# Attention value-product PSUM placement, background modulation DMA queues and the background work plan

A Trainium2 kernel in Tile, reviewed for correctness before it was run.

## The reference

~~~python
import math
import jax, jax.numpy as jnp
from jax import lax
import numpy as np
D_MODEL = 1024
BATCH = 1
SEQ = 256
DEPTH = 2
N_MIXERS = 2
N_HEADS = 8
HEAD_DIM = D_MODEL // N_HEADS
DIFF_HALF = HEAD_DIM // 2
MOBA_BLOCK = 256
MOBA_TOPK = 3
Q_BLOCK = 128
D_FF = -(-8 * D_MODEL // (3 * 256)) * 256
N_BUCKETS = 32
MAX_EXACT = N_BUCKETS // 2
MAX_DISTANCE = 2048
N_MOBA_LAYERS = (DEPTH + 1) // 2
N_DIFF_LAYERS = DEPTH // 2
RMS_EPS = 1e-6
NEG_INF = -1e30
def rms_norm(x, g):
    x32 = x.astype(jnp.float32)
    y = x32 * lax.rsqrt(jnp.mean(x32 * x32, axis=-1, keepdims=True) + RMS_EPS)
    return (y * g.astype(jnp.float32)).astype(x.dtype)
def t5_bucket(rel):
    n = jnp.maximum(rel, 0)
    nf = jnp.maximum(n, 1).astype(jnp.float32)
    large = MAX_EXACT + (jnp.log(nf / MAX_EXACT) / math.log(MAX_DISTANCE / MAX_EXACT)
                         * (N_BUCKETS - MAX_EXACT)).astype(jnp.int32)
    large = jnp.minimum(large, N_BUCKETS - 1)
    return jnp.where(n < MAX_EXACT, n, large)
def moba_attention(h, w_qkv, w_o, rel_table):
    B, S, _ = h.shape
    pad = (-S) % MOBA_BLOCK
    s_pad = S + pad
    nb = s_pad // MOBA_BLOCK
    nq = s_pad // Q_BLOCK
    k_sel_n = min(MOBA_TOPK, nb)
    q, k, v = jnp.split(h @ w_qkv, 3, axis=-1)
    def heads(t):
        t = t.reshape(B, S, N_HEADS, HEAD_DIM).transpose(0, 2, 1, 3)
        return jnp.pad(t, ((0, 0), (0, 0), (0, pad), (0, 0)))
    q = heads(q) * (HEAD_DIM ** -0.5)
    k, v = heads(k), heads(v)
    k_blk = k.reshape(B, N_HEADS, nb, MOBA_BLOCK, HEAD_DIM)
    v_blk = v.reshape(B, N_HEADS, nb, MOBA_BLOCK, HEAD_DIM)
    k_mean = jnp.mean(k_blk, axis=3)
    q_blocks = q.reshape(B, N_HEADS, nq, Q_BLOCK, HEAD_DIM).transpose(2, 0, 1, 3, 4)
    b_idx = jnp.arange(B)[:, None, None, None]
    h_idx = jnp.arange(N_HEADS)[None, :, None, None]
    table_t = rel_table.T
    def one_block(args):
        qb, qi = args
        q_pos = qi * Q_BLOCK + jnp.arange(Q_BLOCK)
        own = qi // (MOBA_BLOCK // Q_BLOCK)
        gate = jnp.einsum('bhqd,bhnd->bhqn', qb, k_mean).astype(jnp.float32)
        gate = jnp.where(jnp.arange(nb) < own, gate, NEG_INF)
        _, sel = lax.top_k(gate, k_sel_n)
        slot_valid = jnp.repeat(jnp.arange(k_sel_n) < own, MOBA_BLOCK)
        k_sel = k_blk[b_idx, h_idx, sel].reshape(B, N_HEADS, Q_BLOCK, k_sel_n * MOBA_BLOCK, HEAD_DIM)
        v_sel = v_blk[b_idx, h_idx, sel].reshape(B, N_HEADS, Q_BLOCK, k_sel_n * MOBA_BLOCK, HEAD_DIM)
        k_pos_sel = (sel[..., None] * MOBA_BLOCK + jnp.arange(MOBA_BLOCK)).reshape(
            B, N_HEADS, Q_BLOCK, k_sel_n * MOBA_BLOCK)
        bias_sel = table_t[h_idx, t5_bucket(q_pos[None, None, :, None] - k_pos_sel)]
        s_sel = jnp.einsum('bhqd,bhqkd->bhqk', qb, k_sel).astype(jnp.float32) + bias_sel.astype(jnp.float32)
        s_sel = jnp.where(slot_valid, s_sel, NEG_INF)
        k_own = lax.dynamic_slice_in_dim(k, own * MOBA_BLOCK, MOBA_BLOCK, axis=2)
        v_own = lax.dynamic_slice_in_dim(v, own * MOBA_BLOCK, MOBA_BLOCK, axis=2)
        k_pos_own = own * MOBA_BLOCK + jnp.arange(MOBA_BLOCK)
        rel_own = q_pos[:, None] - k_pos_own[None, :]
        bias_own = jnp.moveaxis(rel_table[t5_bucket(rel_own)], -1, 0)
        s_own = jnp.einsum('bhqd,bhkd->bhqk', qb, k_own).astype(jnp.float32) + bias_own[None].astype(jnp.float32)
        s_own = jnp.where(rel_own >= 0, s_own, NEG_INF)
        p = jax.nn.softmax(jnp.concatenate([s_sel, s_own], axis=-1), axis=-1).astype(v.dtype)
        n_sel = k_sel_n * MOBA_BLOCK
        return (jnp.einsum('bhqk,bhqkd->bhqd', p[..., :n_sel], v_sel)
                + jnp.einsum('bhqk,bhkd->bhqd', p[..., n_sel:], v_own))
    o = lax.map(one_block, (q_blocks, jnp.arange(nq)))
    o = o.transpose(1, 0, 3, 2, 4).reshape(B, s_pad, D_MODEL)[:, :S]
    return o @ w_o
def diff_attention(h, w_qkv, w_o, lam, subln_g, rel_table, layer_idx):
    B, S, _ = h.shape
    nq = S // Q_BLOCK
    lambda_init = 0.8 - 0.6 * math.exp(-0.3 * layer_idx)
    q, k, v = jnp.split(h @ w_qkv, 3, axis=-1)
    q = q.reshape(B, S, N_HEADS, 2, DIFF_HALF).transpose(0, 2, 3, 1, 4) * (DIFF_HALF ** -0.5)
    k = k.reshape(B, S, N_HEADS, 2, DIFF_HALF).transpose(0, 2, 3, 1, 4)
    v = v.reshape(B, S, N_HEADS, HEAD_DIM).transpose(0, 2, 1, 3)
    lam32 = lam.astype(jnp.float32)
    lam_full = (jnp.exp(jnp.sum(lam32[0] * lam32[1])) - jnp.exp(jnp.sum(lam32[2] * lam32[3]))
                + lambda_init)
    q_blocks = q.reshape(B, N_HEADS, 2, nq, Q_BLOCK, DIFF_HALF).transpose(3, 0, 1, 2, 4, 5)
    k_pos = jnp.arange(S)
    def one_block(args):
        qb, qi = args
        q_pos = qi * Q_BLOCK + jnp.arange(Q_BLOCK)
        rel = q_pos[:, None] - k_pos[None, :]
        bias = jnp.moveaxis(rel_table[t5_bucket(rel)], -1, 0)
        s = jnp.einsum('bhcqd,bhckd->bhcqk', qb, k).astype(jnp.float32) + bias[None, :, None].astype(jnp.float32)
        s = jnp.where(rel >= 0, s, NEG_INF)
        p = jax.nn.softmax(s, axis=-1)
        a = p[:, :, 0] - lam_full * p[:, :, 1]
        return jnp.einsum('bhqk,bhkd->bhqd', a.astype(v.dtype), v)
    o = lax.map(one_block, (q_blocks, jnp.arange(nq)))
    o = o.transpose(1, 2, 0, 3, 4).reshape(B, N_HEADS, S, HEAD_DIM)
    o = rms_norm(o, subln_g) * (1.0 - lambda_init)
    o = o.transpose(0, 2, 1, 3).reshape(B, S, D_MODEL)
    return o @ w_o
def swiglu(h, w_in, w_out):
    g, u = jnp.split(h @ w_in, 2, axis=-1)
    return (jax.nn.silu(g) * u) @ w_out
def first_inputs(seed: int = 0) -> dict:
    key = jax.random.key(seed)
    ks = jax.random.split(key, 16)
    f32 = jnp.float32
    D = D_MODEL
    return {
        "x": jax.random.normal(ks[0], (BATCH, SEQ, D), f32),
        "c": jax.random.normal(ks[1], (BATCH, D), f32),
        "rel_bias": 0.5 * jax.random.normal(ks[2], (N_BUCKETS, N_HEADS), f32),
        "ada_w": jax.random.normal(ks[3], (DEPTH, D, 6 * D), f32) * D ** -0.5,
        "ada_b": 0.01 * jax.random.normal(ks[4], (DEPTH, 6 * D), f32),
        "norm_g": 1.0 + 0.1 * jax.random.normal(ks[5], (DEPTH, 4, D), f32),
        "moba_w_qkv": jax.random.normal(ks[6], (N_MOBA_LAYERS, D, 3 * D), f32) * D ** -0.5,
        "moba_w_o": jax.random.normal(ks[7], (N_MOBA_LAYERS, D, D), f32) * D ** -0.5,
        "diff_w_qkv": jax.random.normal(ks[8], (N_DIFF_LAYERS, D, 3 * D), f32) * D ** -0.5,
        "diff_w_o": jax.random.normal(ks[9], (N_DIFF_LAYERS, D, D), f32) * D ** -0.5,
        "diff_lambda": 0.1 * jax.random.normal(ks[10], (N_DIFF_LAYERS, 4, DIFF_HALF), f32),
        "diff_subln_g": 1.0 + 0.1 * jax.random.normal(ks[11], (N_DIFF_LAYERS, HEAD_DIM), f32),
        "ffn_w_in": jax.random.normal(ks[12], (DEPTH, D, 2 * D_FF), f32) * D ** -0.5,
        "ffn_w_out": jax.random.normal(ks[13], (DEPTH, D_FF, D), f32) * D_FF ** -0.5,
    }
def first_block(x, c, rel_bias, ada_w, ada_b, norm_g, moba_w_qkv, moba_w_o, diff_w_qkv, diff_w_o,
              diff_lambda, diff_subln_g, ffn_w_in, ffn_w_out):
    c_act = jax.nn.silu(c)
    for i in range(DEPTH):
        mod = (c_act @ ada_w[i] + ada_b[i])[:, None, :]
        sh_a, sc_a, g_a, sh_f, sc_f, g_f = jnp.split(mod, 6, axis=-1)
        h = rms_norm(x, norm_g[i, 0]) * (1.0 + sc_a) + sh_a
        if i % N_MIXERS == 0:
            y = moba_attention(h, moba_w_qkv[i // 2], moba_w_o[i // 2], rel_bias)
        else:
            y = diff_attention(h, diff_w_qkv[i // 2], diff_w_o[i // 2], diff_lambda[i // 2],
                               diff_subln_g[i // 2], rel_bias, i)
        x = x + g_a * rms_norm(y, norm_g[i, 1])
        h = rms_norm(x, norm_g[i, 2]) * (1.0 + sc_f) + sh_f
        x = x + g_f * rms_norm(swiglu(h, ffn_w_in[i], ffn_w_out[i]), norm_g[i, 3])
    return x
DEPTH_2 = 1
N_MIXERS_2 = 3
CONF_CONV_WIDTH = 31
POOL_WINDOWS = (2, 4, 8, 16)
POOL_GROUPS = len(POOL_WINDOWS)
POOL_GROUP_DIM = D_MODEL // POOL_GROUPS
SHORT_CONV_WIDTH = 3
FFN_CONV_WIDTH = 3
D_FF_2 = 2816
LN_EPS = 1e-5
N_A = (DEPTH_2 + N_MIXERS_2 - 1) // N_MIXERS_2
N_B = (DEPTH_2 + N_MIXERS_2 - 2) // N_MIXERS_2
N_C = (DEPTH_2 + N_MIXERS_2 - 3) // N_MIXERS_2
def rmsnorm(x, g):
    x32 = x.astype(jnp.float32)
    y = x32 * lax.rsqrt(jnp.mean(x32 * x32, axis=-1, keepdims=True) + RMS_EPS)
    return y.astype(x.dtype) * g
def layernorm(x, g, b):
    x32 = x.astype(jnp.float32)
    mu = jnp.mean(x32, axis=-1, keepdims=True)
    var = jnp.mean(jnp.square(x32 - mu), axis=-1, keepdims=True)
    y = (x32 - mu) * lax.rsqrt(var + LN_EPS)
    return y.astype(x.dtype) * g + b
def causal_dwconv(x, w):
    k, ch = w.shape
    return lax.conv_general_dilated(
        x, w[:, None, :].astype(x.dtype), window_strides=(1,), padding=[(k - 1, 0)],
        dimension_numbers=("NWC", "WIO", "NWC"), feature_group_count=ch)
def conformer_conv_module(h, w1, b1, dw_w, dw_b, ln_g, ln_b, w2, b2):
    u = h @ w1 + b1
    a, gt = jnp.split(u, 2, axis=-1)
    u = a * jax.nn.sigmoid(gt)
    u = causal_dwconv(u, dw_w) + dw_b
    u = jax.nn.silu(layernorm(u, ln_g, ln_b))
    return u @ w2 + b2
def pooling_mixer(h, group_w, group_b, ch_scale):
    bsz, t_len, d = h.shape
    h32 = h.astype(jnp.float32)
    cs = jnp.cumsum(h32, axis=1)
    pos = jnp.arange(1, t_len + 1, dtype=jnp.float32)[None, :, None]
    means = []
    for g, w in enumerate(POOL_WINDOWS):
        csg = cs[..., g * POOL_GROUP_DIM:(g + 1) * POOL_GROUP_DIM]
        prev = jnp.pad(csg, ((0, 0), (w, 0), (0, 0)))[:, :t_len]
        means.append((csg - prev) / jnp.minimum(pos, float(w)))
    pooled = (jnp.concatenate(means, axis=-1) - h32).astype(h.dtype)
    pooled = pooled.reshape(bsz, t_len, POOL_GROUPS, POOL_GROUP_DIM)
    mixed = jnp.einsum("btgc,gcd->btgd", pooled, group_w).reshape(bsz, t_len, d)
    return (mixed + group_b) * ch_scale
def short_conv_mixer(h, w_in, w_conv, w_out):
    bcx = h @ w_in
    gb, gc, v = jnp.split(bcx, 3, axis=-1)
    return (gb * causal_dwconv(gc * v, w_conv)) @ w_out
def conv_ffn(h, w_up, dw_w, dw_b, w_down):
    u = causal_dwconv(h @ w_up, dw_w) + dw_b
    gt, v = jnp.split(u, 2, axis=-1)
    return (jax.nn.silu(gt) * v) @ w_down
def second_inputs(seed: int = 0) -> dict:
    key = jax.random.key(seed)
    ks = iter(jax.random.split(key, 40))
    d, f = D_MODEL, D_FF_2
    def nrm(shape, scale):
        return scale * jax.random.normal(next(ks), shape, jnp.float32)
    def gain(shape):
        return 1.0 + nrm(shape, 0.05)
    return {
        "x": nrm((BATCH, SEQ, d), 1.0),
        "c": nrm((BATCH, d), 1.0),
        "mod_w": nrm((DEPTH_2, d, 6 * d), 0.5 * d ** -0.5),
        "mod_b": nrm((DEPTH_2, 6 * d), 0.02),
        "norm_pre_mix": gain((DEPTH_2, d)),
        "norm_post_mix": gain((DEPTH_2, d)),
        "norm_pre_ffn": gain((DEPTH_2, d)),
        "norm_post_ffn": gain((DEPTH_2, d)),
        "a_pw1_w": nrm((N_A, d, 2 * d), d ** -0.5),
        "a_pw1_b": nrm((N_A, 2 * d), 0.02),
        "a_dw_w": nrm((N_A, CONF_CONV_WIDTH, d), CONF_CONV_WIDTH ** -0.5),
        "a_dw_b": nrm((N_A, d), 0.02),
        "a_ln_g": gain((N_A, d)),
        "a_ln_b": nrm((N_A, d), 0.02),
        "a_pw2_w": nrm((N_A, d, d), d ** -0.5),
        "a_pw2_b": nrm((N_A, d), 0.02),
        "b_group_w": nrm((N_B, POOL_GROUPS, POOL_GROUP_DIM, POOL_GROUP_DIM), POOL_GROUP_DIM ** -0.5),
        "b_group_b": nrm((N_B, d), 0.02),
        "b_scale": gain((N_B, d)),
        "c_in_w": nrm((N_C, d, 3 * d), d ** -0.5),
        "c_conv_w": nrm((N_C, SHORT_CONV_WIDTH, d), SHORT_CONV_WIDTH ** -0.5),
        "c_out_w": nrm((N_C, d, d), d ** -0.5),
        "f_up_w": nrm((DEPTH_2, d, 2 * f), d ** -0.5),
        "f_dw_w": nrm((DEPTH_2, FFN_CONV_WIDTH, 2 * f), FFN_CONV_WIDTH ** -0.5),
        "f_dw_b": nrm((DEPTH_2, 2 * f), 0.02),
        "f_down_w": nrm((DEPTH_2, f, d), f ** -0.5),
    }
def second_block(x, c, mod_w, mod_b, norm_pre_mix, norm_post_mix, norm_pre_ffn, norm_post_ffn,
              a_pw1_w, a_pw1_b, a_dw_w, a_dw_b, a_ln_g, a_ln_b, a_pw2_w, a_pw2_b,
              b_group_w, b_group_b, b_scale,
              c_in_w, c_conv_w, c_out_w,
              f_up_w, f_dw_w, f_dw_b, f_down_w):
    c_act = jax.nn.silu(c)
    for i in range(DEPTH_2):
        mod = c_act @ mod_w[i] + mod_b[i]
        sh_m, sc_m, gt_m, sh_f, sc_f, gt_f = [m[:, None, :] for m in jnp.split(mod, 6, axis=-1)]
        h = rmsnorm(x, norm_pre_mix[i]) * (1.0 + sc_m) + sh_m
        kind, slot = i % N_MIXERS_2, i // N_MIXERS_2
        if kind == 0:
            y = conformer_conv_module(h, a_pw1_w[slot], a_pw1_b[slot], a_dw_w[slot], a_dw_b[slot],
                                      a_ln_g[slot], a_ln_b[slot], a_pw2_w[slot], a_pw2_b[slot])
        elif kind == 1:
            y = pooling_mixer(h, b_group_w[slot], b_group_b[slot], b_scale[slot])
        else:
            y = short_conv_mixer(h, c_in_w[slot], c_conv_w[slot], c_out_w[slot])
        x = x + gt_m * rmsnorm(y, norm_post_mix[i])
        h = rmsnorm(x, norm_pre_ffn[i]) * (1.0 + sc_f) + sh_f
        y = conv_ffn(h, f_up_w[i], f_dw_w[i], f_dw_b[i], f_down_w[i])
        x = x + gt_f * rmsnorm(y, norm_post_ffn[i])
    return x
def setup_inputs(seed=0):
    out = dict(first_inputs(seed))
    for name, value in second_inputs(seed + 1).items():
        if name != "x":
            out[name + "_2"] = value
    return out
def reference(
    x, c, rel_bias, ada_w, ada_b, norm_g, moba_w_qkv, moba_w_o, diff_w_qkv, diff_w_o,
    diff_lambda, diff_subln_g, ffn_w_in, ffn_w_out, c_2, mod_w_2, mod_b_2, norm_pre_mix_2,
    norm_post_mix_2, norm_pre_ffn_2, norm_post_ffn_2, a_pw1_w_2, a_pw1_b_2, a_dw_w_2, a_dw_b_2,
    a_ln_g_2, a_ln_b_2, a_pw2_w_2, a_pw2_b_2, b_group_w_2, b_group_b_2, b_scale_2, c_in_w_2,
    c_conv_w_2, c_out_w_2, f_up_w_2, f_dw_w_2, f_dw_b_2, f_down_w_2,
):
    x = first_block(
        x, c, rel_bias, ada_w, ada_b, norm_g, moba_w_qkv, moba_w_o, diff_w_qkv, diff_w_o,
        diff_lambda, diff_subln_g, ffn_w_in, ffn_w_out,
    )
    return second_block(
        x, c_2, mod_w_2, mod_b_2, norm_pre_mix_2, norm_post_mix_2, norm_pre_ffn_2,
        norm_post_ffn_2, a_pw1_w_2, a_pw1_b_2, a_dw_w_2, a_dw_b_2, a_ln_g_2, a_ln_b_2,
        a_pw2_w_2, a_pw2_b_2, b_group_w_2, b_group_b_2, b_scale_2, c_in_w_2, c_conv_w_2,
        c_out_w_2, f_up_w_2, f_dw_w_2, f_dw_b_2, f_down_w_2,
    )
_drawn_inputs = setup_inputs
def setup_inputs(seed=0):
    import zlib
    import numpy as np
    out = dict(_drawn_inputs(seed))
    spreads = {}
    factors = {'mod_b_2': 2.814,
     'norm_pre_mix_2': 5.671,
     'norm_post_mix_2': 6.04,
     'norm_pre_ffn_2': 4.676,
     'norm_post_ffn_2': 6.213,
     'a_pw1_b_2': 8.0,
     'a_dw_b_2': 7.641,
     'a_ln_g_2': 5.156,
     'a_ln_b_2': 8.0,
     'a_pw2_b_2': 8.0,
     'f_dw_b_2': 8.0}
    for name, (base, spread) in spreads.items():
        noise = np.random.default_rng([zlib.crc32(name.encode()), seed]).standard_normal(out[name].shape)
        drawn = base * np.exp(spread * noise) if base else spread * noise
        out[name] = __import__('jax').numpy.asarray(drawn.astype(out[name].dtype))
    for name, factor in factors.items():
        out[name] = (out[name] * factor).astype(out[name].dtype)
    return out
~~~

## The kernel before

This version passed the check below.

Parts that the change does not touch are left out, as marked.

~~~python
import math
from contextlib import ExitStack, nullcontext
import numpy as np
import concourse.bass as bass
import concourse.tile as tile
from concourse import mybir
from concourse.masks import make_identity
from concourse._compat import with_exitstack
F32 = mybir.dt.float32
F32R = mybir.dt.float32r
AF = mybir.ActivationFunctionType
ALU = mybir.AluOpType
PSUM = bass.MemoryType.PSUM
DRAM = bass.MemoryType.DRAM
P = 128
S = 256
D = 1024
NH = 8
DH = 128
FF = 2816
NK = D // P
EPS = 1e-6
LN_EPS = 1e-5
CW = 31
N_BUCKETS = 32
MAX_DISTANCE = 2048
BIG = 1e30
DVE_TILES = 2
PE_TILES = tuple(range(DVE_TILES, D // P))
UW = S + CW
TURN = (10, 11)
# ... lines 32 to 41 left out
def net(ctx: ExitStack, tc: tile.TileContext, a, out):
    nc = tc.nc
    def pool(name, bufs, **kw):
        return ctx.enter_context(tc.tile_pool(name=name, bufs=bufs, **kw))
# ... lines 46 to 52 left out
    big = pool("big", 1)
    acc = pool("acc", 4, space=PSUM)
    up = pool("up", 2, space=PSUM)
    tr = pool("tr", 2, space=PSUM)
    dram = pool("dram", 1, space=DRAM)
    newest = {}
    spare = ["v", "oh", "ol"]
    def load(parts):
        if spare:
            raw = big.tile([P, 2048], F32, name="raw0", tag=spare.pop())
        else:
            raw = rawp.tile([P, 2048], F32, name="raw")
        for dst, src in parts(raw):
            nc.sync.dma_start(dst, src)
        return raw
    def parked(*tags):
        rooms = []
        for tag in tags:
            if tag == "q":
                for _ in range(2):
                    t = two.tile([P, 1024], F32R, name="park", tag=tag)
                    rooms.append(t)
            else:
                t = big.tile([P, 2, 1024], F32R, name="park", tag=tag)
                rooms += [t[:, 0, :], t[:, 1, :]]
        return rooms
    def split(raw, blocks=False, rooms=None, after=None):
        pieces = []
        for j in range(2):
# ... lines 82 to 84 left out
            else:
                h = hlp.tile([P, 1024], F32R, name="h")
                l = hlp.tile([P, 1024], F32R, name="l")
# ... lines 88 to 109 left out
                    for i, c in enumerate(cols)]
        return parts
    def half_split(raw, rooms=None):
        return [tuple(t.rearrange("p (k n) -> p k n", k=2) for t in hl) for hl in split(raw, rooms=rooms)]
    def half_unit(w, q, cols, rooms=None):
        return half_split(load(half_parts(w, q, cols)), rooms=rooms)
    later = []
    def mm3(ps, lh, ll, rh, rl, start, stop):
        nc.tensor.matmul(ps, lh, rh, start=start, stop=False, skip_group_check=True)
        nc.tensor.matmul(ps, lh, rl, start=False, stop=False, skip_group_check=True)
        last = nc.tensor.matmul(ps, ll, rh, start=False, stop=stop, skip_group_check=True).ins
        for job in later:
            job[0] -= 1
        while later and later[0][0] <= 0:
            with tc.issue_after(last):
                later.pop(0)[1]()
    def flush():
        while later:
            later.pop(0)[1]()
    ident = one.tile([P, P], F32, name="ident")
    make_identity(nc, ident)
    ones32 = one.tile([P, 32], F32, name="ones32")
    nc.vector.memset(ones32, 1.0)
    mhalf = one.tile([P, 2], F32, name="mhalf")
    nc.gpsimd.memset(mhalf, -0.5)
    x = one.tile([P, 2, D], F32, name="x")
    def silu_vec(src, name, queue):
        c = one.tile([P, 8], F32, name=name + "_v")
        queue.dma_start(c, src.rearrange("(p k) -> p k", p=P))
        cs = one.tile([P, 8], F32, name=name + "_s")
        return cs, lambda: nc.scalar.activation(cs, c, AF.Silu)
    c1, make = silu_vec(a["c"][0], "c1", nc.sync)
    make()
    c2, make_c2 = silu_vec(a["c_2"][0], "c2", nc.gpsimd)
    def halves(t):
        return [t[:, 0:512], t[:, 512:1024]]
    def bcast(vec):
        return bass.AP(tensor=vec.tensor, offset=vec.offset, ap=[[0, P], [1, D]])
    def bcast_coef(vec):
        t = coef.tile([P, D], F32, name="coef")
        nc.sync.dma_start(t, bcast(vec))
        return t
    scratch = dram.tile([18, D], F32, name="scratch")
    bquad = one.tile([P, 256], F32, name="bquad")
    gquad = one.tile([P, 256], F32, name="gquad")
    for t in (bquad, gquad):
        nc.gpsimd.memset(t, 0.0)
    def load_quad(vec, t, queue=nc.sync):
        queue.dma_start(t.rearrange("(g r) n -> g r n", r=32)[:, 0, :], vec.rearrange("(g n) -> g n", g=4))
        return t
    def mod_load(w, j, r):
        src = w[:, j * D:j * D + D].rearrange("(p k) n -> p k n", k=8)[:, 2 * r:2 * r + 2, :]
        return load(lambda raw: [(raw.rearrange("p (k n) -> p k n", k=2), src)])
    def mod_sum(w, j, c):
        t = None
        for r in range(4):
            raw = mod_load(w, j, r)
            for kk in range(2):
                k = 2 * r + kk
                src = raw[:, 1024 * kk:1024 * kk + 1024]
                if k == 0:
                    t = one.tile([P, D], F32, name="gemv")
                with tc.issue_after(newest["split"]):
                    if k == 0:
                        nc.vector.tensor_scalar(t, src, c[:, 0:1], None, op0=ALU.mult)
                    else:
                        nc.vector.scalar_tensor_tensor(t, src, c[:, k:k + 1], t, op0=ALU.mult, op1=ALU.add)
            yield t if r == 3 else None
    def mod_finish(row, j, g, slot):
        if g is not None:
            gq = load_quad(g, gquad)
            if j % 3 == 1:
                nc.vector.scalar_tensor_tensor(row, row, 1.0, gq, op0=ALU.add, op1=ALU.mult)
            else:
                nc.vector.tensor_mul(row, row, gq)
        nc.sync.dma_start(scratch[slot].rearrange("(g n) -> g n", g=4),
                          row.rearrange("(g r) n -> g r n", r=32)[:, 0, :])
    def mod_vector(w, b, j, g, slot, c):
        bq = load_quad(b[j * D:j * D + D], bquad)
        for t in mod_sum(w, j, c):
            if t is None:
                yield
        ps = tr.tile([P, 512], F32, name="tr")
        for q in range(4):
            nc.tensor.matmul(ps[32 * q:32 * q + 32, 0:256], ones32, t[:, 256 * q:256 * q + 256],
                             start=True, stop=True, tile_position=(0, 32 * q), skip_group_check=True)
        row = work.tile([P, 256], F32, name="row", tag="w")
        nc.vector.tensor_add(row, ps[:, 0:256], bq)
        mod_finish(row, j, g, slot)
        done.add(slot)
        yield
    jobs = []
    for layer in range(3):
        if layer < 2:
            w, b, c = a["ada_w"][layer], a["ada_b"][layer], c1
            gains = [a["norm_g"][layer, i] for i in range(4)]
        else:
            w, b, c = a["mod_w_2"][0], a["mod_b_2"][0], c2
            gains = [a[n][0] for n in ("norm_pre_mix_2", "norm_post_mix_2", "norm_pre_ffn_2", "norm_post_ffn_2")]
        g_of = {0: None, 1: gains[0], 2: gains[1], 3: None, 4: gains[2], 5: gains[3]}
        for j in (1, 0, 2, 4, 3, 5):
            jobs.append((w, b, j, g_of[j], layer * 6 + j, c))
    done = set()
    def background():
        for job in jobs[2:]:
            w, b, j, g, slot, c = job
            yield from mod_vector(w, b, j, g, slot, c)
    bg = background()
    plan = {"left": 0, "slots": 0, "skip": 0}
    def bg_plan(steps, slots, skip=0):
        plan.update(left=steps, slots=slots, skip=skip)
    def bg_step():
        if plan["skip"]:
            plan["skip"] -= 1
            return
        if plan["slots"] <= 0:
            return
        n = -(-plan["left"] // plan["slots"])
        plan["slots"] -= 1
        plan["left"] -= n
        for _ in range(n):
            next(bg, None)
    def fetch(layer, j):
        slot = layer * 6 + j
        while slot not in done:
            next(bg)
        return bcast_coef(scratch[slot])
    def first_columns():
        rows = work.tile([24, P], F32, name="rowsm", tag="w")
# ... lines 239 to 241 left out
        ps = tr.tile([P, 512], F32, name="tr")
        nc.tensor.transpose(ps[:, 0:24], rows, ident[:24, :24])
        col = one.tile([P, 3, 8], F32, name="mcol")
# ... lines 245 to 247 left out
    def first_rows():
        for h in range(2):
            nc.sync.dma_start(x[:, h, :], a["x"][0, h * P:h * P + P, :])
        for h in range(2):
            ss = small.tile([P, 2], F32, name="ss")
# ... lines 253 to 256 left out
            for n in range(2):
                t = two.tile([P, 512], F32, name="hn")
                nc.vector.tensor_scalar(t, src[n], r, None, op0=ALU.mult)
                ps = tr.tile([P, 512], F32, name="tr")
# ... lines 261 to 265 left out
    def first_load(t):
        w = jobs[0][0]
        tiles = []
        for i in range(4):
            m = rawp.tile([P, 2, 2, 512], F32, name="raw")
            for n, j in enumerate((1, 0)):
                nc.sync.dma_start(m[:, :, n], w[:, j * D + 512 * t:j * D + 512 * t + 512].rearrange(
                    "(p r) n -> p r n", r=8)[:, 2 * i:2 * i + 2, :])
            tiles.append(m)
        return tiles
    def first_tiles(T, t, rows, col):
        c = jobs[0][5]
        g = one.tile([P, 2, 2, 256], F32, name="fgem", tag="gemv")
        if t == 0:
            ps = tr.tile([P, 512], F32, name="tr")
# ... lines 281 to 287 left out
            ps = tr.tile([P, 512], F32, name="tr")
# ... lines 289 to 291 left out
        else:
# ... lines 293 to 298 left out
            ps = tr.tile([P, 512], F32, name="tr")
# ... lines 300 to 304 left out
        m = small.tile([P, 2, 4], F32, name="fcols")
# ... lines 306 to 309 left out
        for b in range(4):
            k = k0 + b
            v = work.tile([P, S], F32, name="fv", tag="w")
# ... lines 313 to 315 left out
    def first_project(w):
        T = new_T("t")
        col = first_columns()
        turned = first_rows()
        vals = [[acc.tile([P, 512], F32, name="acc") for _ in range(2)] for _ in range(2)]
        qk = [up.tile([P, 512], F32, name="up") for _ in range(2)]
# ... lines 322 to 361 left out
    nb = big.tile([P, NH, S], F32, name="nb")
    def bias_tiles():
        st = hlp.tile([P, 1024], F32, name="stage", tag="h")
        hot, tab, u, flip = st[0:N_BUCKETS, 0:384], st[0:N_BUCKETS, 384:392], st[0:NH, 400:784], st[:, 800:928]
        nc.gpsimd.dma_start(tab, a["rel_bias"])
        nc.gpsimd.dma_start(hot, a["hot"])
        nc.gpsimd.dma_start(flip, a["flip"])
        ps = tr.tile([P, 512], F32, name="tr")
        nc.tensor.matmul(ps[:NH, 0:384], tab, hot, start=True, stop=True)
        nc.vector.tensor_scalar(u, ps[:NH, 0:384], -1.0, None, op0=ALU.mult)
        nc.vector.memset(u[:, 256:384], BIG)
        d = dram.tile([NH, 384], F32, name="biasrows")
        nc.gpsimd.dma_start(d, u)
        tps = []
        for i in range(2):
            tp = hlp.tile([P, 1024], F32, name="toep", tag="l")
            nc.gpsimd.dma_start(tp.rearrange("p (h n) -> p h n", h=4),
                                bass.AP(tensor=d.tensor, offset=d.offset + 4 * 384 * i,
                                        ap=[[1, P], [384, 4], [1, S]]))
            tps.append(tp)
        yield
        for i, tp in enumerate(tps):
            for j in range(2):
                ps = tr.tile([P, 512], F32, name="tr")
                nc.tensor.matmul(ps, flip, tp[:, 512 * j:512 * j + 512], start=True, stop=True)
                nc.scalar.activation(nb[:, 4 * i + 2 * j:4 * i + 2 * j + 2, :].rearrange("p h n -> p (h n)"), ps,
                                     AF.Copy)
        yield
    lam_init = 0.8 - 0.6 * math.exp(-0.3 * 1)
    nlam = one.tile([P, 1], F32, name="nlam")
    def lam_col():
        v = a["diff_lambda"][0]
        t = work.tile([P, 4, 64], F32, name="lamv", tag="w")
        nc.gpsimd.dma_start(t, bass.AP(tensor=v.tensor, offset=v.offset, ap=[[0, P], [64, 4], [1, 64]]))
        e = small.tile([P, 2], F32, name="lame")
        j = work.tile([P, 64], F32, name="lamj", tag="w")
# ... lines 398 to 400 left out
        ex = small.tile([P, 2], F32, name="lamx")
        nc.scalar.activation(ex, e, AF.Exp)
        df = small.tile([P, 1], F32, name="lamd")
        nc.vector.tensor_sub(df, ex[:, 1:2], ex[:, 0:1])
        nc.vector.tensor_scalar(nlam, df, -lam_init, None, op0=ALU.add)
    vcol = one.tile([P, 41], F32, name="vcol")
    fcol = one.tile([P, 4, 44], F32, name="fcol")
    dcol = one.tile([P, DVE_TILES, CW], F32, name="dcol")
    def columns():
        r1 = two.tile([41, P], F32, name="rowsa", tag="kk")
        at = 0
        for v, n in ((a["a_pw1_b_2"][0], 16), (a["a_dw_b_2"][0], 8), (a["a_ln_g_2"][0], 8),
                     (a["a_ln_b_2"][0], 8), (a["diff_subln_g"][0], 1)):
            nc.sync.dma_start(r1[at:at + n, :], v.rearrange("(k p) -> k p", p=P))
            at += n
        ps = tr.tile([P, 512], F32, name="tr")
# ... lines 417 to 419 left out
        for i in range(4):
            rf = two.tile([44, P], F32, name="rowsf", tag="kk")
            v = a["f_dw_b_2"][0] if i == 3 else a["f_dw_w_2"][0, i]
            nc.sync.dma_start(rf, v.rearrange("(k p) -> k p", p=P))
            ps = tr.tile([P, 512], F32, name="tr")
            nc.tensor.transpose(ps[:, :44], rf, ident[:44, :44])
            nc.vector.tensor_copy(fcol[:, i, :], ps[:, :44])
        rd = two.tile([CW, DVE_TILES * P], F32, name="rowsd", tag="kk")
        nc.sync.dma_start(rd, a["a_dw_w_2"][0, :, 0:DVE_TILES * P])
        ps = tr.tile([P, 512], F32, name="tr")
        for t in range(DVE_TILES):
            nc.tensor.transpose(ps[:, t * CW:t * CW + CW], rd[:, t * P:t * P + P], ident[:CW, :CW])
        nc.vector.tensor_copy(dcol.rearrange("p t k -> p (t k)"), ps[:, :DVE_TILES * CW])
    sel = one.tile([P, 32], F32, name="sel")
    taps = one.tile([P, 8, 32], F32, name="taps")
    conv_lhs = {}
    def conv_taps():
# ... lines 437 to 440 left out
        for i in range(2):
            r = work.tile([P, 4, 32], F32, name="tapr", tag="w")
            if i == 1:
                nc.vector.memset(r[96:128, 3, :], 0.0)
            for q in range(4):
                m = 4 * i + q
                n = min(4, CW - 4 * m)
                nc.sync.dma_start(r[32 * q:32 * q + 32, 0:n, :],
                                  bass.AP(tensor=w.tensor, offset=w.offset + 4 * m * D, ap=[[32, 32], [D, n], [1, 32]]))
            ps = tr.tile([P, 512], F32, name="tr")
            nc.tensor.transpose(ps[:, 0:P], r.rearrange("p j c -> p (j c)"), ident)
            nc.vector.tensor_copy(taps[:, 4 * i:4 * i + 4, :].rearrange("p m t -> p (m t)"), ps[:, 0:P])
    def conv_weights(ts):
        for t in ts:
            i = PE_TILES.index(t)
            if i < 4:
                if i % 2 == 0:
                    base = big.tile([P, 2, 8, 4, 32], F32, name="dwl", tag=("oh", "ol")[i // 2])
                d = base[:, i % 2]
            elif i == 4:
                d = one.tile([P, 8, 4, 32], F32, name="dwl4", tag="gemv")
            else:
                d = coef.tile([P, 8, 4, 32], F32, name="dwl5", tag="coef")
# ... lines 464 to 468 left out
    def squares(ss, i, src):
        junk = one.tile([P, 512], mybir.dt.bfloat16, name="junk")
        nc.scalar.activation(junk, src, AF.Square, scale=1.0 / 32, accum_out=ss[:, i:i + 1])
    def rstd_of(ss):
        v = small.tile([P, 1], F32, name="var")
        nc.gpsimd.tensor_scalar(v, ss[:, 0:1], ss[:, 1:2], EPS, op0=ALU.add, op1=ALU.add)
        r = small.tile([P, 1], F32, name="rstd")
        nc.gpsimd.tensor_tensor(r, v, mhalf[:, 0:1], op=ALU.pow)
        return r
    def scaled(src, by, tag="hn"):
        ss = small.tile([P, 2], F32, name="ss")
        ts = []
        for n in range(2):
            squares(ss, n, src[n])
            t = two.tile([P, 512], F32, name="hn", tag=tag)
# ... lines 484 to 492 left out
    def new_T(name):
        th = big.tile([P, NK, S], F32R, name=name + "h")
        tl = big.tile([P, NK, S], F32R, name=name + "l")
        return th, tl
    def norm_T(h, scale, shift, T):
# ... lines 498 to 500 left out
        def turn(n, t):
            ps = tr.tile([P, 512], F32, name="tr")
# ... lines 503 to 520 left out
    def project(T, w, c0, tags=(), between=None, early=0):
        ps = [[acc.tile([P, 512], F32, name="acc") for _ in range(2)] for _ in range(2)]
        units = []
        for u in range(4):
# ... lines 525 to 531 left out
            if between and u < 3:
                between(u)
        yield 0, ps[0]
        for n in range(2):
            for u in range(early, 4):
                rows_matmul(ps[1], T, units[u], 2 * u, 1, NK, (n,))
        yield 1, ps[1]
    def cols_matmul(ps, T, unit, between=None):
        for b, (wh, wl) in enumerate(unit):
# ... lines 541 to 544 left out
    def lead(T, w, cols, count):
        units, tiles = [], []
        def half(j, h):
            ps = up.tile([P, 512], F32, name="up")
# ... lines 549 to 554 left out
        for j in range(count):
            units.append([pc for q in range(2) for pc in half_unit(
                w, q, [c + 256 * j for c in cols], parked("v", "nb") if j == q == 0 else None)])
            t = two.tile([P, 2, 512], F32, name="led", tag="q")
            tiles.append(t)
            half(j, 0)
        for j in range(count):
            half(j, 1)
            for b in range(2):
                ps = tr.tile([P, 512], F32, name="tr")
                for i in range(2):
                    for h in range(2):
                        c0 = 256 * i + 128 * b
                        nc.tensor.transpose(ps[:, 256 * i + 128 * h:256 * i + 128 * h + 128],
                                            tiles[j][:, h, c0:c0 + 128], ident)
                yield ps.rearrange("p (b n) -> p b n", b=2)
    def col_blocks(T, w, cols, n, count=2):
        yield from lead(T, w, cols, count)
        for j in range(count, n // 2):
            units = [cols_unit(w, c + 256 * j) for c in cols]
            for b in range(2):
                ps = up.tile([P, 512], F32, name="up")
                pv = ps.rearrange("p (b n) -> p b n", b=2)
                cols_matmul(pv, T, [u[b] for u in units])
                yield pv
    def block(diff, i, blk, q, kk, v, T):
        n = blk + 1
        nk = P * n
        qs = slice(blk * P, blk * P + P)
        nc2 = 2 if diff else 1
        ps = [up.tile([P, 512], F32, name="up") for _ in range(nc2)]
        mn = small.tile([P, nc2, 2], F32, name="mn")
        sm = small.tile([P, nc2, 2], F32, name="sm")
        for b in range(2):
            for c in range(nc2):
                rows = slice(64 * c, 64 * c + 64) if diff else slice(0, P)
                nc.tensor.matmul(ps[c][:, 256 * b:256 * b + nk], q[rows, b, qs], kk[rows, b, 0:nk], start=True,
                                 stop=True, skip_group_check=True)
        e = {}
        for b in range(2):
            for c in range(nc2):
                s = e[b, c] = work.tile([P, nk], F32, name="sc", tag="w")
                nc.vector.tensor_tensor_reduce(out=s, in0=ps[c][:, 256 * b:256 * b + nk],
                                               in1=nb[:, 2 * i + b, S - nk:], scale=1.0, scalar=3.0e38,
                                               op0=ALU.add, op1=ALU.min, accum_out=mn[:, c, b:b + 1])
                nc.scalar.activation(s, s, AF.Exp, bias=mn[:, c, b:b + 1], scale=-1.0, accum_out=sm[:, c, b:b + 1])
        r = small.tile([P, nc2, 2], F32, name="rs")
        nc.vector.reciprocal(r, sm)
        if diff:
            rl = small.tile([P, 2], F32, name="rl")
            nc.vector.scalar_tensor_tensor(rl, r[:, 1, :], nlam, sm[:, 0, :], op0=ALU.mult, op1=ALU.mult)
        for b in range(2):
            if diff:
                nc.vector.scalar_tensor_tensor(e[b, 0], e[b, 1], rl[:, b:b + 1], e[b, 0], op0=ALU.mult, op1=ALU.add)
            else:
                nc.vector.tensor_scalar(e[b, 0], e[b, 0], r[:, 0, b:b + 1], None, op0=ALU.mult)
        if i < 3:
            yield
        yield
        pt = tr.tile([P, 512], F32, name="tr")
        for b in range(2):
            for k in range(n):
                nc.tensor.transpose(pt[:, (n * b + k) * P:(n * b + k) * P + P], e[b, 0][:, k * P:k * P + P], ident)
        et = two.tile([P, 2, n, P], F32, name="et", tag="hn")
        nc.scalar.activation(et.rearrange("p b k n -> p (b k n)"), pt[:, 0:2 * nk], AF.Copy)
        yield
        po = tr.tile([P, 512], F32, name="tr")
        for b in range(2):
            vs = slice((2 * i + b) * DH, (2 * i + b) * DH + DH)
            for k in range(n):
                lr = (v[:, k, vs], et[:, b, k, :])
                nc.tensor.matmul(po[:, b * P:b * P + P], *(lr[::-1] if diff else lr), start=k == 0, stop=k == blk,
                                 skip_group_check=True)
        pv, pn = (po[:, j:j + 256].rearrange("p (b n) -> p b n", b=2) for j in (0, 256))
        dst = [t[:, 2 * i:2 * i + 2, qs] for t in T]
        if not diff:
            nc.scalar.activation(dst[0], pv, AF.Copy)
            nc.vector.tensor_sub(dst[1], pv, dst[0].bitcast(F32))
            return
        ss = small.tile([P, 2], F32, name="oss")
        junk = one.tile([P, 512], mybir.dt.bfloat16, name="junk")
        for b in range(2):
            nc.scalar.activation(junk[:, 0:128], pv[:, b, :], AF.Square, scale=r[:, 0, b:b + 1],
                                 accum_out=ss[:, b:b + 1])
        var = small.tile([P, 2], F32, name="ovar")
        nc.gpsimd.tensor_scalar(var, ss, 1.0 / DH, EPS, op0=ALU.mult, op1=ALU.add)
        rn = small.tile([P, 2], F32, name="orstd")
        nc.gpsimd.tensor_tensor(rn, var, mhalf, op=ALU.pow)
        o = work.tile([P, 2, P], F32, name="on", tag="w")
        for b in range(2):
            nc.vector.tensor_scalar(o[:, b, :], pv[:, b, :], r[:, 0, b:b + 1], rn[:, b:b + 1], op0=ALU.mult,
                                    op1=ALU.mult)
        yield
        for b in range(2):
            nc.tensor.transpose(pn[:, b, :], o[:, b, :], ident)
        nc.scalar.activation(dst[0], pn, AF.Identity, scale=subg)
        nc.vector.scalar_tensor_tensor(dst[1], pn, subg, dst[0].bitcast(F32), op0=ALU.mult, op1=ALU.subtract)
    def attention(diff, T, w_qkv, w_o, first):
        v = big.tile([P, 2, D], F32, name="v")
        pairs = []
        scale = -float(DH // (2 if diff else 1)) ** -0.5
        def pair(pq, pk):
            q = two.tile([P, 2, S], F32, name="q")
            nc.scalar.activation(q, pq.rearrange("p (b n) -> p b n", b=2), AF.Copy, scale=scale)
            yield
            kk = two.tile([P, 2, S], F32, name="kk")
            nc.scalar.activation(kk, pk.rearrange("p (b n) -> p b n", b=2), AF.Copy)
            pairs.append((q, kk))
        if first:
            T, qk, vals = first_project(w_qkv)
            for h, ps in enumerate(vals):
                for n in range(2):
                    nc.scalar.activation(v[:, h, 512 * n:512 * n + 512], ps[n], AF.Copy)
            for _ in pair(*qk):
                pass
            next(bias)
            lam_col()
        else:
            for h, ps in project(T, w_qkv, 2 * D, ("oh", "ol")):
                for n in range(2):
                    nc.scalar.activation(v[:, h, 512 * n:512 * n + 512], ps[n], AF.Copy)
        O = new_T("o")
        flight, waiting = [], []
        def step(new):
            if new and waiting:
                flight.append(waiting.pop(0))
            for g in flight[::-1]:
                if next(g, flight) is flight:
                    flight.remove(g)
        turns = [0]
        def slot():
            turns[0] += 1
            step(turns[0] % 2)
        def heads(i):
            q, kk = pairs[i]
            for blk in range(2):
                waiting.append(block(diff, i, blk, q, kk, v, O))
        if first:
            heads(0)
        for i in range(len(pairs), 4):
            pq = acc.tile([P, 512], F32, name="acc")
            cols_matmul(pq.rearrange("p (b n) -> p b n", b=2), T, cols_unit(w_qkv, 256 * i), slot)
            bg_step()
            pk = acc.tile([P, 512], F32, name="acc")
            made = pair(pq, pk)
            next(made)
            cols_matmul(pk.rearrange("p (b n) -> p b n", b=2), T, cols_unit(w_qkv, D + 256 * i), slot)
            bg_step()
            next(made, None)
            heads(i)
        step(True)
        def between(u):
            step(True)
            while u == 3 and (waiting or flight):
                step(True)
        yield from project(O, w_o, 0, (), between, 1)
    def swiglu(T, w_in, w_out, hooks):
        NCH = FF // 256
        LAG = 2
        ups, ms, hid, downs = {}, {}, {}, {}
        banks = [[acc.tile([P, 512], F32, name="acc") for _ in range(2)] for _ in range(2)]
# ... lines 716 to 718 left out
        def up_half(j, h):
            ps = up.tile([P, 512], F32, name="up")
# ... lines 721 to 726 left out
        def gated(ps):
            g = work.tile([P, 256], F32, name="sg", tag="w")
            nc.scalar.activation(g, ps[:, 0:256], AF.Silu)
            m = work.tile([P, 256], F32, name="m", tag="w")
            nc.vector.tensor_mul(m, g, ps[:, 256:512])
            return m
        def parts(v, shape, room=None):
            mh, ml = room or [work.tile(shape, F32R, name=n, tag="w") for n in ("mh", "ml")]
# ... lines 735 to 737 left out
        def turn(j, h):
            m = ms.pop((j, h))
            ps = tr.tile([P, 512], F32, name="tr")
# ... lines 741 to 745 left out
        def up_cols(j):
            units = [cols_unit(w_in, c + 256 * j) for c in (0, FF)]
            kept = two.tile([P, 2, 2, S], F32R, name="kept", tag="q") if j >= NCH - 2 else None
            for b in range(2):
                ps = up.tile([P, 512], F32, name="up")
# ... lines 751 to 768 left out
        for d in range(NCH):
# ... lines 770 to 781 left out
            bg_step()
        yield 0, banks[0]
        for n in range(2):
            for d in late:
                down_half(d, 1, (n,))
        yield 1, banks[1]
    def conformer(T, w1, w2, b2):
        lw = conv_lhs
        ud = dram.tile([D, UW], F32, name="ud")
        us = {}
        z = None
        for t, pv in enumerate(col_blocks(T, w1, [0, D], NK)):
            if t == 0:
                z = big.tile([P, NK, S], F32, name="z", tag="nb")
            if t == 4:
                conv_weights(PE_TILES[4:])
            sg = work.tile([P, S], F32, name="sg", tag="w")
            nc.scalar.activation(sg, pv[:, 1, :], AF.Sigmoid, bias=b_pw1[:, 8 + t:9 + t])
            if t in PE_TILES:
                u = two.tile([P, UW], F32, name="up", tag="kk")
            else:
                if not us:
                    ub = big.tile([P, DVE_TILES, UW], F32, name="ud", tag="v")
                u = us[t] = ub[:, t, :]
            nc.gpsimd.memset(u[:, 0:CW - 1], 0.0)
            nc.gpsimd.memset(u[:, S + CW - 1:], 0.0)
            nc.vector.scalar_tensor_tensor(u[:, CW - 1:S + CW - 1], pv[:, 0, :], b_pw1[:, t:t + 1], sg,
                                           op0=ALU.add, op1=ALU.mult)
            if t in PE_TILES:
                nc.sync.dma_start(ud[t * P:t * P + P, :], u)
        def conv_dve(ts):
            for t in ts:
# ... lines 814 to 820 left out
        def conv_pe(t, h):
            ur = hlp.tile([P, 4, P + 28], F32, name="ur", tag="hl"[t % 2])
            for j in range(4):
                src = ud[t * P:t * P + P, h * P + j:]
                nc.sync.dma_start(ur[32 * j:32 * j + 32], bass.AP(tensor=ud.tensor, offset=src.offset,
                                                                ap=[[UW, 32], [32 * UW, 4], [1, P + 28]]))
            ps = acc.tile([P, 512], F32, name="acc")
# ... lines 828 to 833 left out
        G = new_T("t")
        def ln_stats(h):
            hs = slice(h * P, h * P + P)
            pss = []
            st = small.tile([P, 2, 6], F32, name="bst")
            for n in range(2):
                ps = tr.tile([P, 512], F32, name="tr")
# ... lines 841 to 845 left out
            mv = small.tile([P, 2], F32, name="bmv")
            nc.vector.bn_aggr(mv, st)
            var = small.tile([P, 1], F32, name="var")
            nc.gpsimd.tensor_scalar(var, mv[:, 1:2], LN_EPS, None, op0=ALU.add)
            r = small.tile([P, 1], F32, name="rstd")
            nc.gpsimd.tensor_tensor(r, var, mhalf[:, 0:1], op=ALU.pow)
            ts = []
            for n in range(2):
                t = two.tile([P, 512], F32, name="hn")
# ... lines 855 to 857 left out
        def ln_apply(h, ts):
            hs = slice(h * P, h * P + P)
            for n, t in enumerate(ts):
                ps = up.tile([P, 512], F32, name="up")
                sv = two.tile([P, 4, P], F32, name="sv", tag="kk")
# ... lines 863 to 886 left out
        bb = two.tile([P, D], F32, name="bb", tag="q")
        nc.sync.dma_start(bb, bcast(b2))
        for h, ps in project(G, w2, 0, (), between):
            ys = []
            for n in range(2):
                y = two.tile([P, 512], F32, name="y", tag="kk")
                nc.vector.tensor_add(y, ps[n], bb[:, 512 * n:512 * n + 512])
                ys.append(y)
            yield h, ys
    def conv_ffn(T, w_up, w_down):
        NT = FF // P
        banks = [[acc.tile([P, 512], F32, name="acc") for _ in range(2)] for _ in range(2)]
        hid, downs = {}, {}
        blocks = col_blocks(T, w_up, [0, FF], NT)
        def up_tile(t):
            pv = next(blocks)
            zz = two.tile([P, 2, S], F32, name="zz", tag="q")
# ... lines 904 to 909 left out
                    nc.vector.scalar_tensor_tensor(zz[:, b, lag:], pv[:, b, 0:S - lag], fcol[:, i, f:f + 1],
                                                   zz[:, b, lag:], op0=ALU.mult, op1=ALU.add)
            g = work.tile([P, 256], F32, name="sg", tag="w")
            nc.scalar.activation(g, zz[:, 0, :], AF.Silu)
            m = work.tile([P, 256], F32, name="m", tag="w")
            nc.vector.tensor_mul(m, g, zz[:, 1, :])
            mh = work.tile([P, S], F32R, name="mh", tag="w")
            ml = work.tile([P, S], F32R, name="ml", tag="w")
            nc.scalar.activation(mh, m, AF.Copy)
            nc.vector.tensor_sub(ml, m, mh.bitcast(F32))
            hid[t] = (mh, ml)
        def down_half(t, h, ns=(0, 1)):
            mh, ml = (m[:, h * P:h * P + P] for m in hid[t])
            wh, wl = downs[t // 2][t % 2]
            for n in ns:
                sl = slice(512 * n, 512 * n + 512)
                mm3(banks[h][n], mh, ml, wh[:, sl], wl[:, sl], t == 0, t == NT - 1)
        late = []
        LAG = 2
        for t in range(NT + LAG):
            if t < NT:
                up_tile(t)
                bg_step()
            d = t - LAG
            if d >= 0:
                if d % 2 == 0:
                    downs[d // 2] = rows_unit(w_down, d, 0)
                down_half(d, 0)
                if d < NT - 4:
                    down_half(d, 1)
                else:
                    late.append(d)
        yield 0, banks[0]
        for n in range(2):
            for d in late:
                down_half(d, 1, (n,))
        yield 1, banks[1]
    T = None
    bias = bias_tiles()
    hooks = ({4: columns, 6: conv_taps}, {5: lambda: conv_weights(PE_TILES[0:2]), 7: lambda: conv_weights(PE_TILES[2:4])})
    stages = []
    for layer in range(2):
        w_qkv, w_o = ((a["moba_w_qkv"][0], a["moba_w_o"][0]), (a["diff_w_qkv"][0], a["diff_w_o"][0]))[layer]
        stages.append((layer, 2, lambda T, l=layer, q=w_qkv, o=w_o: attention(l == 1, T, q, o, l == 0)))
        stages.append((layer, 5, lambda T, l=layer: swiglu(T, a["ffn_w_in"][l], a["ffn_w_out"][l], hooks[l])))
    stages.append((2, 2, lambda T: conformer(T, a["a_pw1_w_2"][0], a["a_pw2_w_2"][0], a["a_pw2_b_2"][0])))
    stages.append((2, 5, lambda T: conv_ffn(T, a["f_up_w_2"][0], a["f_down_w_2"][0])))
    plans = ((12, 10, 0), (16, 17), (12, 12), (20, 17), (0, 0), (4, 4, 4))
    for i, (layer, gate, run) in enumerate(stages):
        bg_plan(*plans[i])
        for h, ys in run(T):
            if h == 0:
                g = fetch(layer, gate)
                if i + 1 < len(stages):
                    l2, j2 = (layer, 3) if gate == 2 else (layer + 1, 0)
                    scale, shift = halves(fetch(l2, j2 + 1)), halves(fetch(l2, j2))
                    T = new_T("o" if i == 4 else "t")
            residual(h, ys, g)
            if i + 1 < len(stages):
                norm_T(h, scale, shift, T)
            else:
                for n in range(2):
                    sl = slice(512 * n, 512 * n + 512)
                    nc.sync.dma_start(out[0, h * P:h * P + P, sl], x[:, h, sl])
_INS = ["x", "c", "rel_bias", "ada_w", "ada_b", "norm_g", "moba_w_qkv", "moba_w_o", "diff_w_qkv", "diff_w_o",
        "diff_lambda", "diff_subln_g", "ffn_w_in", "ffn_w_out", "c_2", "mod_w_2", "mod_b_2", "norm_pre_mix_2",
        "norm_post_mix_2", "norm_pre_ffn_2", "norm_post_ffn_2", "a_pw1_w_2", "a_pw1_b_2", "a_dw_w_2", "a_dw_b_2",
        "a_ln_g_2", "a_ln_b_2", "a_pw2_w_2", "a_pw2_b_2", "f_up_w_2", "f_dw_w_2", "f_dw_b_2", "f_down_w_2"]
def kernel(**inputs):
    import concourse.bacc as _bacc
    from concourse.bass_utils import run_bass_kernel_spmd as _run
    nc = _bacc.Bacc("TRN2", target_bir_lowering=False, num_devices=1)
    arrays, aps = {}, {}
    host = {n: np.ascontiguousarray(inputs[n]) for n in _INS}
    host["hot"] = bucket_rows()
    host["flip"] = np.ascontiguousarray(np.eye(P, dtype=np.float32)[::-1])
    for n, v in host.items():
        arrays[f"in_{n}_dram"] = v
        aps[n] = nc.dram_tensor(f"in_{n}_dram", v.shape, mybir.dt.from_np(v.dtype), kind="ExternalInput").ap()
    out = nc.dram_tensor("out_0_dram", (1, S, D), F32, kind="ExternalOutput").ap()
    with tile.TileContext(nc) as tc:
        net(tc, aps, out)
    r = _run(nc, [arrays], core_ids=[0])
    return r.results[0]["out_0_dram"]
~~~

## The change

The change aims to remove stalls in the two attention stages. The value product `po` of the first five head-pair blocks moves from the two-slot `tr` pool to the four-slot `acc` pool, which has spare banks until the output projection starts; in the differential layer those blocks also get one more step before their final transposes. The small DMAs of the modulation vectors move from the sync queue to the gpsimd queue, so that they do not sit between weight loads. The first stage's background plan becomes 15 steps over 8 slots, so more of the modulation work runs early.

~~~diff
--- before.py
+++ after.py
@@ -153,9 +153,9 @@
     bquad = one.tile([P, 256], F32, name="bquad")
     gquad = one.tile([P, 256], F32, name="gquad")
     for t in (bquad, gquad):
         nc.gpsimd.memset(t, 0.0)
-    def load_quad(vec, t, queue=nc.sync):
+    def load_quad(vec, t, queue=nc.gpsimd):
         queue.dma_start(t.rearrange("(g r) n -> g r n", r=32)[:, 0, :], vec.rearrange("(g n) -> g n", g=4))
         return t
     def mod_load(w, j, r):
         src = w[:, j * D:j * D + D].rearrange("(p k) n -> p k n", k=8)[:, 2 * r:2 * r + 2, :]
@@ -181,9 +181,9 @@
             if j % 3 == 1:
                 nc.vector.scalar_tensor_tensor(row, row, 1.0, gq, op0=ALU.add, op1=ALU.mult)
             else:
                 nc.vector.tensor_mul(row, row, gq)
-        nc.sync.dma_start(scratch[slot].rearrange("(g n) -> g n", g=4),
+        nc.gpsimd.dma_start(scratch[slot].rearrange("(g n) -> g n", g=4),
                           row.rearrange("(g r) n -> g r n", r=32)[:, 0, :])
     def mod_vector(w, b, j, g, slot, c):
         bq = load_quad(b[j * D:j * D + D], bquad)
         for t in mod_sum(w, j, c):
@@ -617,9 +617,10 @@
                 nc.tensor.transpose(pt[:, (n * b + k) * P:(n * b + k) * P + P], e[b, 0][:, k * P:k * P + P], ident)
         et = two.tile([P, 2, n, P], F32, name="et", tag="hn")
         nc.scalar.activation(et.rearrange("p b k n -> p (b k n)"), pt[:, 0:2 * nk], AF.Copy)
         yield
-        po = tr.tile([P, 512], F32, name="tr")
+        roomy = 2 * i + blk < 5
+        po = acc.tile([P, 512], F32, name="acc") if roomy else tr.tile([P, 512], F32, name="tr")
         for b in range(2):
             vs = slice((2 * i + b) * DH, (2 * i + b) * DH + DH)
             for k in range(n):
                 lr = (v[:, k, vs], et[:, b, k, :])
@@ -643,8 +644,10 @@
         o = work.tile([P, 2, P], F32, name="on", tag="w")
         for b in range(2):
             nc.vector.tensor_scalar(o[:, b, :], pv[:, b, :], r[:, 0, b:b + 1], rn[:, b:b + 1], op0=ALU.mult,
                                     op1=ALU.mult)
+        if roomy:
+            yield
         yield
         for b in range(2):
             nc.tensor.transpose(pn[:, b, :], o[:, b, :], ident)
         nc.scalar.activation(dst[0], pn, AF.Identity, scale=subg)
@@ -953,9 +956,9 @@
         stages.append((layer, 2, lambda T, l=layer, q=w_qkv, o=w_o: attention(l == 1, T, q, o, l == 0)))
         stages.append((layer, 5, lambda T, l=layer: swiglu(T, a["ffn_w_in"][l], a["ffn_w_out"][l], hooks[l])))
     stages.append((2, 2, lambda T: conformer(T, a["a_pw1_w_2"][0], a["a_pw2_w_2"][0], a["a_pw2_b_2"][0])))
     stages.append((2, 5, lambda T: conv_ffn(T, a["f_up_w_2"][0], a["f_down_w_2"][0])))
-    plans = ((12, 10, 0), (16, 17), (12, 12), (20, 17), (0, 0), (4, 4, 4))
+    plans = ((15, 8, 0), (16, 17), (12, 12), (20, 17), (0, 0), (4, 4, 4))
     for i, (layer, gate, run) in enumerate(stages):
         bg_plan(*plans[i])
         for h, ys in run(T):
             if h == 0:
~~~

## The check

The check is the build for the chip, then a run in the instruction-level simulator with its race detector on. The run must end, and the outputs must be finite and agree with the reference within bounds. The ways it can end:

A. it passes
B. a data race: two accesses to the same memory (SBUF, PSUM or DRAM) that nothing orders, a PSUM bank conflict among them
C. a semaphore race: a wait that different increments can meet, or an increment or clear that is not ordered with a wait and can change what the wait sees
D. deadlock or hang: instructions wait on each other for ever, whether the build finds the cycle, the simulator stops, or the run times out
E. NaN or inf turns up in an output or on the way
F. wrong values: finite, but they differ from the reference by more than the check allows
G. a read of memory that was never written or still holds another tile's data, or an access out of bounds
H. the build refuses the kernel: no space, an operand or instruction that the hardware rules do not allow, or a check of the builder such as low-precision accumulation
I. the chip stops the program with an error

## The review, before the run

**`po` in `acc`, first layer.** Assume `cols_matmul` calls `slot` once per `b`; its body is not shown. There are then four slots per `i`, and a new block starts on each odd turn. Blocks B0 to B5 start at turns 1, 3, 5, 7, 9 and 11. `po` is made on the fourth step, so B4 makes it at turn 12, before `project` touches `acc`. B5 makes it inside `project` and correctly stays in `tr`. This agrees with `roomy = 2 * i + blk < 5`. Here `po` is read in the step that writes it.

**`po` in `acc`, differential layer.** Starts are at turns 5, 7, 9, 11, 13 and 15. B4 writes `po` at 16 and, with the extra yield, finishes at step 18, in `between(0)`. By then the code has issued the first writes of two `ps` tiles. A fourth `ps` tile must wait for B4's bank. B4's final transposes need only `o`, `ident` and `po`, so they can be scheduled ahead of it. This is at most a stall, not a cycle. Earlier, at most two `po` are live beside `pq` or `pk`, which fits four slots.

**PSUM bits.** `po` owns a whole bank. Its `b` groups run one after the other, and `pn` uses other columns, as before. No other group shares the bank.

**DMA queues.** The Trainium skill page on DMA says that a shared queue does not order dependent DMAs, so sync-to-sync never protected `scratch`. Tile's dependency on the DRAM tile must order the store against `bcast_coef`, and it does so across queues too. `bquad` and `gquad` are ordinary tiles whose readers are tracked. Dtypes match, and gpsimd is a legal issuer.

**Background plan.** This is the doubtful place. Each `mod_vector` takes four `next(bg)` calls: three `None` yields and the last one. `jobs[2:]` has 16 vectors, so 64 steps. The old plans, 12 + 16 + 12 + 20 + 0 + 4, sum to exactly 64, and each boundary (12, 28, 40, 60) ends a vector.

With 15 in the first stage the boundaries are 15, 31, 43 and 63. `fetch` does not repair this, because it only advances when a slot is missing. At 63, slot 17 (layer 2, `j` = 5) has done three of four steps when the conformer starts. Its accumulator, `t = one.tile([P, D], F32, name="gemv")`, is still live.

The conformer plan is `(0, 0)`, so nothing advances it there. But `conv_weights(PE_TILES[4:])` allocates `d = one.tile([P, 8, 4, 32], F32, name="dwl4", tag="gemv")`. If `one` has one buffer, as its name says, `dwl4` waits for the accumulator's release.

That release needs step 64. The step is issued in `conv_ffn` after four skipped calls, and its vector ops carry `tc.issue_after(newest["split"])` on a split of that stage. Those splits need `h` and `l` slots that follow the conformer's `ur` tiles and `w2` pieces. The `w2` pieces are freed only by matmuls that read `G`, and `G` needs the convolution of tile 6, whose weights are `dwl4`. The final matmul into `tr` also follows `ln_stats`' `tr` tiles in tag order. The circle is closed.

**What could break that circle.** The first stage shows six `bg_step()` calls. With exactly six, `(15, 8)` gives 2 × 6 = 12 steps and the old alignment survives. Seven calls give 14, and eight or more give 15. The old slot count, 10 for the first layer against 6 visible calls, suggests four hidden calls per projection. Swiglu must also hide calls: with only the eleven visible ones the old kernel would reach the conformer at 50 steps, mid-vector, and it passed.

**Safe.** Shapes, layouts and arithmetic are unchanged. `bg` resumes across stages with its own local state, and `bquad` stays valid until the vector ends.

Least trusted: `plans = ((15, 8, 0), ...` against the shared `gemv` slot.

A 0.20, B 0.03, C 0.01, D 0.70, E 0.01, F 0.02, G 0.01, H 0.02, I 0.00

Forecast: D

## The result

The version deadlocked.

~~~text
DeadlockException: Deadlock detected!
Tile dwl4_7413 (needed by I-7414, InstTensorTensor from kernel.py::465) is waiting for a slot of tag 'gemv' of pool 'one' (bufs=1); all of that tag's slots are held by gemv_6751.
Tile coef_8366 (needed by I-8367, InstDMACopy from kernel.py::150) is waiting for a slot of tag 'coef' (without tag= or offset=, a tile's tag is its name) of pool 'coef' (bufs=3); all of that tag's slots are held by coef_8362, coef_8364, dwl5_7422.
Tile h_8288 (needed by I-8290, InstActivation from kernel.py::92) is waiting for a slot of tag 'h' (without tag= or offset=, a tile's tag is its name) of pool 'hlp' (bufs=8); all of that tag's slots are held by h_8217, h_8222, h_8264, h_8269, ur_7850, ur_7951, ur_8029, ur_8131.
Tile park_8501 (needed by I-8508, InstActivation from kernel.py::92) is waiting for a slot of tag 'nb' of pool 'big' (bufs=1); all of that tag's slots are held by z_7273.
Tile raw_8551 (needed by I-8552, InstDMACopy from kernel.py::66) is waiting for a slot of tag 'raw' (without tag= or offset=, a tile's tag is its name) of pool 'rawp' (bufs=4); all of that tag's slots are held by raw_8286, raw_8334, raw_8502, raw_8511.
If the tiles on a line above must be live at the same time, raise bufs= for their tag or give some of them another tag.
  line 993, in kernel: with tile.TileContext(nc) as tc:
~~~

## The repair

A later version passed the same check. Against the failing version:

~~~diff
--- before.py
+++ after.py
@@ -951,19 +951,19 @@
     bias = bias_tiles()
     hooks = ({4: columns, 6: conv_taps}, {5: lambda: conv_weights(PE_TILES[0:2]), 7: lambda: conv_weights(PE_TILES[2:4])})
     stages = []
     for layer in range(2):
         w_qkv, w_o = ((a["moba_w_qkv"][0], a["moba_w_o"][0]), (a["diff_w_qkv"][0], a["diff_w_o"][0]))[layer]
         stages.append((layer, 2, lambda T, l=layer, q=w_qkv, o=w_o: attention(l == 1, T, q, o, l == 0)))
         stages.append((layer, 5, lambda T, l=layer: swiglu(T, a["ffn_w_in"][l], a["ffn_w_out"][l], hooks[l])))
     stages.append((2, 2, lambda T: conformer(T, a["a_pw1_w_2"][0], a["a_pw2_w_2"][0], a["a_pw2_b_2"][0])))
     stages.append((2, 5, lambda T: conv_ffn(T, a["f_up_w_2"][0], a["f_down_w_2"][0])))
-    plans = ((15, 8, 0), (16, 17), (12, 12), (20, 17), (0, 0), (4, 4, 4))
+    plans = ((12, 7, 0), (16, 17), (12, 12), (20, 17), (0, 0), (4, 4, 4))
     for i, (layer, gate, run) in enumerate(stages):
         bg_plan(*plans[i])
         for h, ys in run(T):
             if h == 0:
                 g = fetch(layer, gate)
                 if i + 1 < len(stages):
                     l2, j2 = (layer, 3) if gate == 2 else (layer + 1, 0)
                     scale, shift = halves(fetch(l2, j2 + 1)), halves(fetch(l2, j2))
                     T = new_T("o" if i == 4 else "t")
~~~

## Why

**The fault.** The line is `plans = ((15, 8, 0), (16, 17), ...`. The plans set how many times `bg_step` may advance the generator `bg` in each stage, and `mod_vector` uses four advances per vector. Three are `None` yields; the fourth does the last load, the last two vector ops and the matmuls into `tr`. `jobs[2:]` holds 16 vectors, so 64 advances.

The old plans end the first four stages at 12, 28, 40 and 60, each a multiple of four. With 15 they end at 15, 31, 43 and 63. `bg_step` takes 2 advances on each of its first seven calls and 1 on the eighth. Seven calls would therefore give 14 and an end at 62. Six, the number visible in the first stage, would give 12 and no overlap, so the deadlock implies at least seven.

Either way the sixteenth vector (advances 61 to 64, slot 17) is unfinished when the conformer starts. Its plan is `(0, 0)`. Its `fetch` calls want slots 14, 16 and 15, which are done by advance 60, so nothing advances `bg` there.

**Code order.** First comes `gemv_6751`, the accumulator `t = one.tile([P, D], F32, name="gemv")`. Second comes `dwl4_7413`, from `d = one.tile([P, 8, 4, 32], F32, name="dwl4", tag="gemv")`, made when `conv_weights(PE_TILES[4:])` runs at `t == 4`. Last come the remaining accesses of `gemv_6751`, issued in `conv_ffn` after four skipped `bg_step` calls. The tool gives the tag one slot: "(bufs=1); all of that tag's slots are held by gemv_6751". So `dwl4` waits for a release that depends on instructions written after it.

**Why those cannot overtake.** `dwl4` holds the weights of tile 6 (`PE_TILES` runs from 2 to 7). Without them the convolution cannot finish, and the other lines show what that holds up:

- `z_7273` keeps tag `nb`, so `park_8501`, from `parked("v", "nb")` in `conv_ffn`'s `lead`, cannot be written.
- Four `ur` tiles and four `h` pieces fill tag `h`, so the split that needs `h_8288` stalls.
- `dwl5_7422` and two coefficient rows fill `coef`.
- Loads whose splits cannot finish fill the four `raw` slots, so `raw_8551` waits. The last `mod_load` writes a `raw` tile later in code order, so it waits behind these. Its vector ops also carry `tc.issue_after(newest["split"])`.

So the circle is: accumulator, its last load, the `raw` slots, the splits, the convolution, `dwl4`, and back to the accumulator.

**The repair.** It changes one line, to `((12, 7, 0), ...`. The 12 removes the fault. It puts the stage ends back at 12, 28, 40 and 60, so no accumulator is open while `conv_weights` borrows the slot. Even if the calls deliver fewer, the first stage's `fetch` of slots 2, 4 and 3 tops the count up to 12. The 7 sets only the pace (2, 2, 2, 2, 2, 1, 1); 15 over 7 slots would still plan 15 (not run).

The repair keeps the gpsimd queues, `roomy` and the extra `yield`, and that version passed, so those do not cause a deadlock by themselves. It cures the fault for these numbers, since the overlap no longer occurs. The tag is still shared, and nothing in the printed code asserts the alignment. A separate slot for `dwl4` would remove the dependence on it, if space allows (not run).

**Not settled.** The evidence does not show whether the accumulator stood at 62 or 63. The message does not name the instructions that `gemv_6751` still awaited; that link is read from the code.

## On a chip

Nothing reaches a chip: the build stops with the `DeadlockException` when the `TileContext` closes, so there is no program to run. This rests on the tool message; no run on a chip is shown.

## The review in hindsight

The forecast was right, with the right cause. The deciding step was to add up the plans: "With 15 in the first stage the boundaries are 15, 31, 43 and 63." The review then checked that `fetch` would not top the vector up, and looked for another user of the accumulator's slot, finding `tag="gemv"` in `conv_weights`. Its condition, "If `one` has one buffer", is confirmed by the tool's `bufs=1`. Inferring hidden `bg_step` calls from the old slot count, and from the fact that the old kernel passed, kept the doubt about six calls in proportion.

The account of the circle is correct but partial. It goes through the `h` and `l` slots, and the `h_8288` line bears that out. It leaves out two routes visible in the code: `parked("v", "nb")` waits for `z`, whose tag is `nb`, and the last `mod_load` needs a `raw` slot behind loads that cannot be split. The review's two other main suspicions, the `acc` slots and the DMA queues, were closed as safe. The repaired version keeps both changes and passes.

## What to carry to other kernels

When a change retimes background work that runs as a generator, add up its advances at every stage boundary and see which tiles are open there. A tile that spans a boundary holds its slot until its last access, which may be written much later in the code. If another tile of that tag is first written in between, look for a path from that tile to the holder's last access; with one buffer, such a path is a deadlock at build time. Treat the numbers in a schedule table as correctness constraints wherever tags are shared.
